# A change to a kernel

A Trainium2 kernel in raw Bass. Each change is traced through the code before it is run; then its result is given, and at the end why.

## The inputs

From the reference program:

~~~python
D_MODEL = 1024
BATCH = 1
SEQ = 512
DEPTH = 2
DEC_BATCH = 8
DEC_SEQ = 8
PAST_LEN = 1024
PAGE_SIZE = 128
N_A_LAYERS = DEPTH // 2
N_B_LAYERS = DEPTH - N_A_LAYERS
D_FF = 2816
CONV_WIDTH = 31
CONV_INNER = D_MODEL
GROUPS = ((128, 1), (512, 4), (2048, 16))
N_GROUPS = 3
HEADS_PER_GROUP = 8
HEAD_DIM = 64
ATTN_WIDTH = HEADS_PER_GROUP * HEAD_DIM
Q_WIDTH = N_GROUPS * ATTN_WIDTH
KV_WIDTH = N_GROUPS * 2 * ATTN_WIDTH
N_BUCKETS = 32
MAX_DISTANCE = 2048
QBLOCK = 128
EPS = 1e-6
NEG_INF = -1e30
kernel_name = "yoco_conformer_dilated_attn_step"
_drawn_inputs = setup_inputs
def setup_inputs(seed: int = 0) -> dict:
    key = jax.random.key(seed)
    ks = jax.random.split(key, 24)
    def nrm(k, shape, scale):
        return jax.random.normal(k, shape, jnp.float32) * scale
    def buf(w):
        return min(w, PAST_LEN)
    kvshape = (2, HEADS_PER_GROUP, HEAD_DIM)
    return {
        "x_prompt": nrm(ks[0], (BATCH, SEQ, D_MODEL), 1.0),
        "x_sample": nrm(ks[1], (DEC_BATCH, DEC_SEQ, D_MODEL), 1.0),
        "state_conv": nrm(ks[2], (N_A_LAYERS, DEC_BATCH, CONV_WIDTH - 1, CONV_INNER), 0.5),
        "cache_kv_w128": nrm(ks[3], (DEC_BATCH, buf(GROUPS[0][0])) + kvshape, 1.0),
        "cache_kv_w512": nrm(ks[4], (DEC_BATCH, buf(GROUPS[1][0])) + kvshape, 1.0),
        "cache_kv_w2048": nrm(ks[5], (DEC_BATCH, buf(GROUPS[2][0])) + kvshape, 1.0),
        "norms": 1.0 + nrm(ks[6], (DEPTH, 3, D_MODEL), 0.02),
        "ffn_w_in": nrm(ks[7], (DEPTH, 2, D_MODEL, 2 * D_FF), D_MODEL ** -0.5),
        "ffn_w_out": nrm(ks[8], (DEPTH, 2, D_FF, D_MODEL), D_FF ** -0.5),
        "conv_w_pw1": nrm(ks[9], (N_A_LAYERS, D_MODEL, 2 * CONV_INNER), D_MODEL ** -0.5),
        "conv_b_pw1": nrm(ks[10], (N_A_LAYERS, 2 * CONV_INNER), 0.02),
        "conv_w_dw": nrm(ks[11], (N_A_LAYERS, CONV_WIDTH, CONV_INNER), CONV_WIDTH ** -0.5),
        "conv_b_dw": nrm(ks[12], (N_A_LAYERS, CONV_INNER), 0.02),
        "conv_ln_g": 1.0 + nrm(ks[13], (N_A_LAYERS, CONV_INNER), 0.02),
        "conv_ln_b": nrm(ks[14], (N_A_LAYERS, CONV_INNER), 0.02),
        "conv_w_pw2": nrm(ks[15], (N_A_LAYERS, CONV_INNER, D_MODEL), CONV_INNER ** -0.5),
        "conv_b_pw2": nrm(ks[16], (N_A_LAYERS, D_MODEL), 0.02),
        "norm_kv": 1.0 + nrm(ks[17], (D_MODEL,), 0.02),
        "w_kv": nrm(ks[18], (D_MODEL, KV_WIDTH), D_MODEL ** -0.5),
        "attn_w_q": nrm(ks[19], (N_B_LAYERS, D_MODEL, Q_WIDTH), D_MODEL ** -0.5),
        "attn_w_o": nrm(ks[20], (N_B_LAYERS, ATTN_WIDTH, D_MODEL), ATTN_WIDTH ** -0.5),
        "rel_bias": nrm(ks[21], (N_BUCKETS, N_GROUPS * HEADS_PER_GROUP), 0.5),
        "norm_final": 1.0 + nrm(ks[22], (D_MODEL,), 0.02),
    }
def setup_inputs(seed=0):
    import zlib
    import numpy as np
    out = dict(_drawn_inputs(seed))
    spreads = {}
    factors = {'conv_ln_g': 4.029,
     'conv_ln_b': 4.637,
     'conv_b_pw2': 2.859,
     'norm_kv': 8.162,
     'norm_final': 8.045}
    for name, (base, spread) in spreads.items():
        noise = np.random.default_rng([zlib.crc32(name.encode()), seed]).standard_normal(out[name].shape)
        drawn = base * np.exp(spread * noise) if base else spread * noise
        out[name] = __import__('jax').numpy.asarray(drawn.astype(out[name].dtype))
    for name, factor in factors.items():
        out[name] = (out[name] * factor).astype(out[name].dtype)
    return out
~~~

## The kernel

This version passes the check below. Parts that the changes do not touch are left out, as marked.

~~~python
import concourse.bass as bass
from concourse import mybir
import numpy as np
f32, f32r = mybir.dt.float32, mybir.dt.float32r
ALU, ACT, AX = mybir.AluOpType, mybir.ActivationFunctionType, mybir.AxisListType
P = 128
D, FF, SEQ, NB, NT = 1024, 2816, 512, 8, 8
SMP = NB * NT
TOK = SEQ + SMP
HALF = TOK // 2
KD, KF = D // P, FF // P
CW = 31
# ... lines 13 to 15 left out
HEADS, HD, AW = 8, 64, 512
PAIRS = HEADS * HD // P
# ... lines 18 to 21 left out
SLOT = KF // 2 * P
# ... lines 23 to 30 left out
SC = CN + 3 * NT
_W_PHASES = ("ffn0_in", "ffn0_out", "pw1", "pw2", "ffn1_in", "ffn1_out", "kv", "ffn2_in", "ffn2_out",
             "q", "wo", "ffn3_in", "ffn3_out")
CHUNKS = dict(pw1=16, pw2=8, kv=24, q=12, wo=4, **{f"ffn{n}_in": 2 * KF for n in range(4)},
              **{f"ffn{n}_out": 2 * KD for n in range(4)})
SIZE = dict(pw1=8 * P, pw2=8 * P, kv=8 * P, q=8 * P, wo=8 * P, **{f"ffn{n}_in": 8 * P for n in range(4)},
            **{f"ffn{n}_out": SLOT for n in range(4)})
MTILES = dict(pw1=16, pw2=0, kv=0, q=12, wo=0, **{f"ffn{n}_in": 2 * KF for n in range(4)},
              **{f"ffn{n}_out": 0 for n in range(4)})
CB = {ph: sum(CHUNKS[x] for x in _W_PHASES[:n]) for n, ph in enumerate(_W_PHASES)}
MB = {ph: sum(MTILES[x] for x in _W_PHASES[:n]) for n, ph in enumerate(_W_PHASES)}
# ... lines 42 to 47 left out
def bias_onehots():
# ... lines 49 to 58 left out
    hot, bad = np.zeros((2, P, SC), np.float32), np.zeros((NT, SC), np.float32)
    for t in range(NT):
        dist = np.full(SC, -1)
# ... lines 62 to 66 left out
        for g in range(3):
            lag = t - np.arange(NT)
            dist[CN + g:SC:3] = np.where((lag >= 0) & (lag % DIL[g] == 0), lag, -1)
        top = np.full(SC, WIN[0])
        top[C1:C2], top[C2:C0] = WIN[1], WIN[2]
        ok = (dist >= 0) & (dist <= top)
        c = np.arange(SC)[ok]
        hot[t // 4, 32 * (t % 4) + bucket(dist[ok]), c] = 1.0
        bad[t, ~ok] = 1.0
    rows = np.zeros((NT, P), np.float32)
    for t in range(NT):
        for j in range(PAIRS):
            rows[t, [32 * j + t, 32 * j + NT + t]] = NEG
    return one, hot, bad, rows
PAST = 1024
class Steps:
    def __init__(self, engine, sem):
        self.engine, self.sem, self.n, self.i, self.per = engine, sem, 0, None, 0
    def mark(self, instruction):
        instruction.then_inc(self.sem, 1)
        self.n += 1
    def wait(self, back=0):
        at = self.n - back
        self.engine.wait_ge(self.sem, at if self.i is None else self.i * self.per + at)
    def loop(self, i, per):
        self.i, self.per, self.start = i, per, self.n
    def end(self, times):
        assert self.n - self.start == self.per, (self.n - self.start, self.per)
        self.n, self.i = self.start + self.per * times, None
def trunk_program(nc, I, O):
    sb0 = (nc.sbuf_usable_end - nc.sbuf_bytes_remaining + 63) // 64 * 64
    at = [sb0]
    def place(name, shape, dt=f32):
        t = nc.alloc_sbuf_tensor_at(name, shape, dt, offset=at[0])
        at[0] += (int(np.prod(shape[1:])) * 4 + 31) // 32 * 32
        return t
    xT = place("xT", [P, KD, 2, HALF])
    hH = place("hH", [P, KD, 2, HALF], f32r)
    hL = place("hL", [P, KD, 2, HALF], f32r)
    w_at = at[0]
    wst = place("wst", [P, 4, SLOT])
    wH = place("wH", [P, 2, SLOT], f32r)
    wL = place("wL", [P, 2, SLOT], f32r)
    rstd = place("rstd", [P, 2, HALF])
    par = place("par", [P, KD, NPAR])
    ident = place("ident", [P, P])
    ones = place("ones", [P, P])
    ta = place("ta", [P, 2, HALF])
    tb = place("tb", [P, 2, HALF])
    eps = place("eps", [P, 1])
    rstdT = place("rstdT", [P, 8])
    void = place("void", [P, 2])
    A0 = at[0]
    def region(*what):
        at[0] = A0
        got = [place(*w) for w in what]
        assert at[0] <= A_END, (what, at[0] - A0)
# ... lines 124 to 127 left out
    UE = 30 + SEQ + NB * (30 + NT)
    UW = UE + 2
    VW = UE - 2
    stR, ucat, cT, un, wR, wQ, id32, cH, cL = region(
        ("stR", [120, 2, D]), ("ucat", [P, KD, UW]), ("cT", [P, KD, 2, HALF]),
        ("un", [P, KD, SMP]), ("wR", [P, NQ, KD, NS]), ("wQ", [P, 4, KD, NS]), ("id32", [P, 32]),
        ("cH", [P, KD, 2, HALF], f32r), ("cL", [P, KD, 2, HALF], f32r))
    c_end = at[0]
    at[0] = c_end - 2 * KD * TOK * 4
    uV, dW = place("uV", [P, 2, 4, VW]), place("dW", [P, 2, 4, NS, 32])
    assert at[0] <= c_end
    at[0] = A0
    cst = place("cst", [SMP, 2, D])
    at[0] = A0 + 2 * D * 4
    Rsb, sbias0 = place("Rsb", [24, R_LEN]), place("sbias0", [P, SC])
    at[0] = sb0 + KD * TOK * 4
    relE, relq, E1, E2, Ebad, sel, selm = (
        place("relE", [33, 24]), place("relq", [P, 24]), place("E1", [33, R_LEN]), place("E2", [P, 2, SC]),
        place("Ebad", [NT, SC]), place("sel", [P, 2, 3, P]), place("selm", [NT, P]))
    assert at[0] <= sb0 + 3 * KD * TOK * 4
    kvst, = region(("kvst", [P, 2, TT, AW]))
    qT, oT, qc, vin, kin, bT, pT = region(
        ("qT", [P, 12, TOK]), ("oT", [P, PAIRS, 2, HALF]), ("qc", [P, 2, 3, 4, P]), ("vin", [P, 12, AW]),
        ("kin", [P, 12, P]), ("bT", [P, 2, T0W + 2 * P]), ("pT", [P, 2, 768]))
    at[0] = A0 + (12 * TOK + PAIRS * TOK) * 4
    kcB, vcB, kTs = place("kcB", [P, 9, AW]), place("vcB", [P, 9, AW]), place("kTs", [P, PAIRS, SC])
    qs, vnB, stS, oSs = place("qs", [P, 12, 32]), place("vnB", [24, AW]), place("stS", [P, 4]), place("oSs", [P, P])
    assert at[0] <= A_END
    at[0] = w_at
    vcA, vnA = place("vcA", [P, 9, AW]), place("vnA", [24, AW])
    assert at[0] <= w_at + 4 * SLOT * 4
    vc, vn = (vcA, vcB), (vnA, vnB)
    kn = [t[0:24].rearrange("p a b -> p (a b)")[:, 0:AW] for t in (ta, tb)]
    oH, oL = region(("oH", [P, PAIRS, 2, HALF], f32r), ("oL", [P, PAIRS, 2, HALF], f32r))
    H0 = sb0 + KD * TOK * 4
    at[0] = H0
    kT, sP, oS, stat = (place("kT", [P, 12, P]), place("sP", [P, 2, 768]), place("oS", [P, 4, P]),
                        place("stat", [P, 32]))
    prompt_end, at[0] = at[0], H0
    sS, ptS, sbias = place("sS", [P, SC]), place("ptS", [P, 10, P]), place("sbias", [P, SC])
    at[0] = max(at[0], prompt_end)
    kcA = place("kcA", [P, 9, AW])
    assert at[0] <= H0 + 2 * KD * TOK * 4
    kc = (kcA, kcB)
    at[0] = H0
    yg, yst = place("yg", [P, KD, 2, HALF]), place("yst", [P, 2, D])
    assert at[0] <= H0 + 2 * KD * TOK * 4
    ps = nc.alloc_psum_tensor("ps", [P, 8, 512], f32)
    def pair(p):
        return ps[:, 2 * p:2 * p + 2, 0:HALF]
    def tile(t, k):
        return t[:, k] if isinstance(k, int) else t[:, bass.ds(k, 1)].rearrange("p o a b -> p (o a) b")
    def tokens(t, k=None):
        return (t[:] if k is None else tile(t, k)).rearrange("p a b -> p (a b)")
    def column(k, row):
        return par[:, k:k + 1, row] if isinstance(k, int) else par[:, bass.ds(k, 1), row]
    def pair_queries(copy, j, h2):
        q = slice(HD * h2, HD * (h2 + 1))
        src = qT[q, :, 0:SEQ].rearrange("p (g j) (a r) -> p g j r a", g=3, r=4)
        src = src[:, :, j] if isinstance(j, int) else src[:, :, bass.ds(j, 1)].rearrange("p g o r a -> p g (o r) a")
        for g in range(3):
            nx = copy(qc[q, h2, g, :, ::-1], src[:, g])
        return nx
    rvec = nc.dram_tensor("rvec", (24, R_LEN), f32, kind="Internal").ap()
    sbd = nc.dram_tensor("sbd", (P, SC), f32, kind="Internal").ap()
    kvs = nc.dram_tensor("kvs", (TOK, 6 * AW), f32, kind="Internal").ap()
    kvs3 = kvs.rearrange("t (g x) -> (t g) x", g=3)
    names = """par_in x_in0 x_in1 bias_in st_in rvec_out sbd_out sbias_in kv_out0 kv_out1 kv_copy cache_copy
        state_copy conv_out y_out0 y_out1 w_h w_ready pe_chunk wo_even evac x_ready h_h h_ready
        sq_ready ss_done std_ready ssT_done stdT_ready silu_done act_in act_h act_ready ident_ready
        consts_ready par_t par_ready x_t b_mm b_ev sel_ready glu_done st_t st_ready u_ready u_t u_ev
        c_ready mu_mm cc_ready csq_ready var_mm lnstd_ready ln_in kv_evac wr_ready wq_in taps_ready uv_in0 uv_in1
        conv_mm cp_ready un_ready q_ready k_in v_in
        b_in0 b_in1 kt_tr kt_d kt_a qc_zero qc_a qc_d s_done s_evac sm_ready p_ready pt_done
        pt_ready pv_done o_evac ot_done ot_ready kc_in0 kc_in1 vc_in0 vc_in1 ktr ktd kta ss_mm sm2
        p2 os_ready ot2 ptr_d ptr_a ptr_mm pv2 o2 yg_ready yt y_ready dve_self act_self pool_self""".split()
    S = {n: nc.alloc_semaphore(n) for n in names}
    w_in = [nc.alloc_semaphore(f"w_in{s}") for s in range(4)]
    FB = {f"ffn{n}_in": KF * n for n in range(4)}
    HB, hn = {}, 0
    for name, k in (("ffn0_in", 8), ("pw1", 8), ("pw2", 8), ("ffn1_in", 8), ("kv", 8), ("ffn2_in", 8), ("q", 8),
                    ("wo", 4), ("ffn3_in", 8)):
        HB[name] = hn
        hn += k
    XV = dict(ffn0_in=0, pw1=1, ffn1_in=2, kv=3, ffn2_in=3, q=4, ffn3_in=5, final=6)
    GAIN = dict(ffn0_in=NORM, pw1=NORM + 1, ffn1_in=NORM + 2, kv=NORM_KV, ffn2_in=NORM + 3, q=NORM + 4,
                ffn3_in=NORM + 5, final=NORM_F)
    AFTER = dict(ffn0_out="pw1", pw2="ffn1_in", ffn1_out="kv", ffn2_out="q", wo="ffn3_in", ffn3_out="final")
    ROUND = dict(ffn0_in=1, pw1=2, ffn1_in=3, ffn2_in=4, q=5, ffn3_in=6)
    ROUNDT = dict(kv=1, final=2)
    block_cm = nc.Block()
    block = block_cm.__enter__()
    w_view = {}
    for n in range(4):
        w_view[f"ffn{n}_in"] = I["ffn_w_in"][n // 2, n % 2].rearrange("(k p) n -> p k n", p=P)
        w_view[f"ffn{n}_out"] = I["ffn_w_out"][n // 2, n % 2].rearrange("(k p) n -> p k n", p=P)
    w_view["pw1"] = I["conv_w_pw1"][0].rearrange("(k p) n -> p k n", p=P)
    w_view["pw2"] = I["conv_w_pw2"][0].rearrange("(k p) n -> p k n", p=P)
    w_view["kv"] = I["w_kv"].rearrange("(k p) n -> p k n", p=P)
    w_view["q"] = I["attn_w_q"][0].rearrange("(k p) n -> p k n", p=P)
    w_view["wo"] = I["attn_w_o"][0].rearrange("(k p) n -> p k n", p=P)
    def chunk_source(sp, ph, i, s):
# ... lines 230 to 239 left out
        if ph == "kv":
            return w[:, 2 * s:2 * s + 2, bass.ds(at_col(i * AW), AW)]
        return w[:, :, bass.ds(at_col(i * 8 * P + s * 2 * P), 2 * P)]
    @block.sync
    def _(sp):
        xp = I["x_prompt"][0].rearrange("(k p) n -> p k n", p=P)
        xs = I["x_sample"].rearrange("b t n -> (b t) n")
        def x_half(h):
            cols = slice(h * (D // 2), (h + 1) * (D // 2))
            sp.dma_start(xr[:, 0:4, cols], xp[:, :, cols]).then_inc(S[f"x_in{h}"], 16)
            sp.dma_start(xr[0:SMP, 4, cols], xs[:, cols]).then_inc(S[f"x_in{h}"], 16)
# ... lines 251 to 323 left out
        for ph in ("ffn1_in", "ffn1_out", "kv", "ffn2_in", "ffn2_out"):
# ... lines 325 to 331 left out
        sp.wait_ge(S["pe_chunk"], CB["q"])
        rt = rvec.tensor
        def pair_keys(j):
            for g in range(3):
                src = kvs[0:SEQ, 2 * g * AW + j * P:2 * g * AW + (j + 1) * P]
                src = src.rearrange("(k p) n -> p k n", p=P) if g == 0 else src.rearrange("(a r) n -> a r n", r=4)
                sp.dma_start(kin[:, 4 * g:4 * g + 4, :], src).then_inc(S["k_in"], 16)
        def head_bias(j, h2):
            for g, (off, step, col, n) in enumerate(((0, 4, 0, T0W), (R0_LEN, 1, T0W, P),
                                                     (R0_LEN + R1_LEN, 1, T0W + P, P))):
                src = bass.AP(rt, (8 * g + 2 * j + h2) * R_LEN + off, [[step, P], [1, n]])
                sp.dma_start(bT[:, h2, col:col + n], src).then_inc(S[f"b_in{h2}"], 16)
        pair_keys(0)
        head_bias(0, 0)
        head_bias(0, 1)
        for g in range(3):
            src = kvs[0:SEQ, (2 * g + 1) * AW:(2 * g + 2) * AW]
            src = src.rearrange("(k p) n -> p k n", p=P) if g == 0 else src.rearrange("(a r) n -> a r n", r=4)
            sp.dma_start(vin[:, 4 * g:4 * g + 4, :], src).then_inc(S["v_in"], 16)
        stream("q", 1)
        c512 = I["cache_kv_w512"].rearrange("b (k p) v h d -> b p k v (h d)", p=P)
        c128 = I["cache_kv_w128"].rearrange("b p v h d -> b p v (h d)")
        c2048 = I["cache_kv_w2048"].rearrange("b (k m t) v h d -> b k m t v (h d)", k=4, t=16)
        def cache_rows(b, kv):
            dst, new, sem = ((kc[b % 2], kn[b % 2], f"kc_in{b % 2}"), (vc[b % 2], vn[b % 2][:], f"vc_in{b % 2}"))[kv]
            sp.dma_start(dst[:, 0:4, :], c512[b, :, :, kv, :]).then_inc(S[sem], 16)
            for k in range(4):
                sp.dma_start(dst[:, 4 + k, :], c2048[b, k, :, 0:NT, kv, :]).then_inc(S[sem], 16)
            sp.dma_start(dst[:, 8, :], c128[b, :, kv, :]).then_inc(S[sem], 16)
            r0 = (SEQ + NT * b) * 3
            sp.dma_start(new, kvs3[r0:r0 + 24, kv * AW:(kv + 1) * AW]).then_inc(S[sem], 16)
        for j in range(1, PAIRS):
            sp.wait_ge(S["kt_tr"], 3 * j)
            pair_keys(j)
            if j == 1:
                sp.wait_ge(S["pe_chunk"], CB["wo"])
                sp.wait_ge(S["sq_ready"], 5)
                cache_rows(0, 0)
                sp.wait_ge(S["w_ready"], CB["wo"])
                cache_rows(0, 1)
            for h2 in range(2):
                sp.wait_ge(S["s_evac"], 8 * j + h2)
                head_bias(j, h2)
        sp.wait_ge(S["ot_ready"], PAIRS)
        sp.dma_start(sbias[:], sbd).then_inc(S["sbias_in"], 16)
        cache_rows(1, 0)
        cache_rows(1, 1)
        for b in range(2, NB):
            sp.wait_ge(S["ktr"], 12 * (b - 1))
            cache_rows(b, 0)
            sp.wait_ge(S["pv2"], b - 1)
            cache_rows(b, 1)
        sp.wait_ge(S["pv2"], NB - 1)
        stream("wo")
        stream("ffn3_in")
        stream("ffn3_out")
        sp.wait_ge(S["kv_copy"], 16 * 6)
        sp.wait_ge(S["cache_copy"], 16 * 24)
        sp.wait_ge(S["state_copy"], 16)
        sp.wait_ge(S["conv_out"], 16 * 9)
        for t in range(TT):
            sp.wait_ge(S["y_ready"], t + 1)
            out = S[f"y_out{t % 2}"]
            if t < 4:
                sp.dma_start(O["y_prompt"][0, t * P:(t + 1) * P, :], yst[:, t % 2, :]).then_inc(out, 16)
            else:
                sp.dma_start(O["y_sample"].rearrange("b t n -> (b t) n"), yst[0:SMP, t % 2, :]
                             ).then_inc(out, 16)
        sp.wait_ge(S["y_out0"], 16 * 3)
        sp.wait_ge(S["y_out1"], 16 * 2)
    @block.gpsimd
    def _(pool):
        me = Steps(pool, S["pool_self"])
        me.mark(nc.gpsimd.memset(ident[:], 0.0))
        me.wait()
        nc.gpsimd.affine_select(out=ident[:], in_=ident[:], compare_op=ALU.not_equal, fill=1.0, base=0,
                                pattern=[[-1, P]], channel_multiplier=1).then_inc(S["ident_ready"], 1)
        def squares(version):
            for k in range(KD):
                pool.wait_ge(S["x_ready"], KD * version + k + 1)
                if k == 0:
                    me.mark(nc.gpsimd.tensor_tensor(tokens(tb), tokens(xT, k), tokens(xT, k), ALU.mult))
                    continue
                me.mark(nc.gpsimd.tensor_tensor(tokens(ta), tokens(xT, k), tokens(xT, k), ALU.mult))
                me.wait()
                add = nc.gpsimd.tensor_tensor(tokens(tb), tokens(tb), tokens(ta), ALU.add)
                if k < KD - 1:
                    me.mark(add)
                    me.wait()
                else:
                    add.then_inc(S["sq_ready"], 1)
        def shift_cache(g, entries=range(NB), ph=None, start=0, every=0):
            for at_, b in enumerate(entries):
                if ph:
                    pool.wait_ge(S["pe_chunk"], CB[ph] + start + at_ * every)
                n = CACHE[g] - NT
                src = I[f"cache_kv_w{WIN[g]}"][b, NT:CACHE[g]].rearrange("t v h d -> t (v h d)")
                dst = O[f"kv{g}_sample"][b, 0:n].rearrange("t v h d -> t (v h d)")
                pool.dma_start(dst, src).then_inc(S["cache_copy"], 16)
# ... lines 431 to 435 left out
        pool.dma_start(O["conv_sample"][0, :, 0:CW - 1 - NT], I["state_conv"][0, :, NT:]).then_inc(S["state_copy"], 16)
# ... lines 437 to 449 left out
        me.mark(nc.gpsimd.memset(relE[32:33, :], NEG))
        me.wait()
        me.mark(nc.gpsimd.memset(sel[:], 0.0))
        me.wait()
        pool.wait_ge(S["bias_in"], 16 * 9)
        for tg in range(2):
            for t4 in range(4):
                t = 4 * tg + t4
                q = slice(32 * t4, 32 * t4 + 32)
                dst = sel[q, tg, :, :].rearrange("p g (j x) -> p g j x", j=PAIRS)[:, :, :, t:t + NT + 1:NT]
                src = relq[q, :].rearrange("p (g j x) -> p g j x", g=3, j=PAIRS)
                nx = nc.gpsimd.tensor_copy(dst.rearrange("p g j x -> p (g j) x"), src.rearrange("p g j x -> p (g j) x"))
        nx.then_inc(S["sel_ready"], 1)
        for b in range(NB):
# ... lines 464 to 466 left out
            pool.dma_start(O["conv_sample"][0, b, CW - 1 - NT:], cst[b * NT:(b + 1) * NT, 1, :]
# ... lines 468 to 471 left out
        for n in range(6):
            pool.wait_ge(S["kv_evac"], 5 * n + 10)
            cols = slice(n * AW, (n + 1) * AW)
            out = S[f"kv_out{n % 2}"]
            pool.dma_start(kvs[0:SEQ, cols].rearrange("(k p) n -> p k n", p=P), kvst[:, n % 2, 0:4, :]).then_inc(out, 16)
            pool.dma_start(kvs[SEQ:TOK, cols], kvst[0:SMP, n % 2, 4, :]).then_inc(out, 16)
        pool.wait_ge(S["kv_out0"], 16 * 6)
        pool.wait_ge(S["kv_out1"], 16 * 6)
        for g in range(3):
            keep = min(WIN[g], SEQ)
            cols = slice(2 * g * AW, 2 * (g + 1) * AW)
            pool.dma_start(O[f"kv{g}_prompt"][0].rearrange("t v h d -> t (v h d)"), kvs[SEQ - keep:SEQ, cols]
                           ).then_inc(S["kv_copy"], 16)
            pool.dma_start(O[f"kv{g}_sample"][:, CACHE[g] - NT:].rearrange("b t v h d -> b t (v h d)"),
                           kvs[SEQ:TOK, cols].rearrange("(b t) n -> b t n", t=NT)).then_inc(S["kv_copy"], 16)
# ... lines 487 to 493 left out
    def _(act):
        me = Steps(act, S["act_self"])
# ... lines 496 to 520 left out
        def ffn_in(ph):
            std(ph)
            n = CHUNKS[ph] // 4
            def body(i, last):
                for u in range(2):
# ... lines 526 to 529 left out
                    nc.scalar.activation(ta[:], ta[:], ACT.Silu).then_inc(S["silu_done"], 1)
                    split_high(i * 4 + (CB[ph] + 2 * u + 3), (2 * u + 3) % 4, size)
                    act.wait_ge(S["act_in"], f + (FB[ph] + 1))
                    nc.scalar.copy(tile(actH, f), tb[:]).then_inc(S["act_h"], 1)
# ... lines 534 to 561 left out
        for ct in range(KD):
# ... lines 563 to 566 left out
            nc.scalar.activation(tb[:], tb[:], ACT.Sigmoid, bias=column(ct, B_PW1 + 1)).then_inc(S["glu_done"], 1)
# ... lines 568 to 579 left out
        for k in range(KD):
# ... lines 581 to 583 left out
            nc.scalar.activation((ta, tb)[k % 2][:], cT[:, k], ACT.Square).then_inc(S["csq_ready"], 1)
# ... lines 585 to 587 left out
        for k in range(KD):
            act.wait_ge(S["ln_in"], k + 1)
            me.mark(nc.scalar.activation(cT[:, k], cT[:, k], ACT.Silu, scale=par[:, k:k + 1, LN_G],
                                         bias=par[:, k:k + 1, LN_B]))
            me.wait()
            nc.scalar.copy(cH[:, k], cT[:, k]).then_inc(S["h_h"], 1)
        for m in range(KD):
# ... lines 595 to 597 left out
            if m == 2:
                act.wait_ge(S["b_mm"], 2)
                for n, (a, b) in enumerate(((C1, C2), (C2, C0), (C0, SC))):
# ... lines 601 to 606 left out
        std_tokens("kv")
        with act.Fori(0, 5) as i:
            for s in range(4):
                split_high(i * 4 + (CB["kv"] + 2 + s), (s + 2) % 4, SIZE["kv"])
        for s in range(4):
            split_high(CB["kv"] + 20 + 2 + s, (s + 2) % 4, SIZE["kv"] if s < 2 else NEXT_SIZE["kv"])
# ... lines 613 to 631 left out
        def prompt_pair(j, last):
            for u in range(8):
                act.wait_ge(S["pt_done"], j * 8 + (u + 1))
                act.wait_ge(S["pv_done"], j * 8 + (u + 1))
                nc.scalar.copy(pT[:, u % 2, :], ps[:, 4:6, :].rearrange("p a b -> p (a b)")[:, 0:768]
                               ).then_inc(S["pt_ready"], 1)
# ... lines 638 to 650 left out
        with act.Fori(0, PAIRS - 1) as j:
            prompt_pair(j, False)
        prompt_pair(PAIRS - 1, True)
        def kt_copies(i, u, groups):
            for g in groups:
                act.wait_ge(S["ktr"], i * 24 + (12 * u + g + 1))
                jj, x = divmod(g, 3)
                a, n = ((C1, 512), (C2, 512), (C0, SC - C0))[x]
                nc.scalar.copy(kTs[:, jj, a:a + n], ps[:, (3, 4, 5, 7)[g % 4], 0:n]).then_inc(S["kta"], 1)
        early, late = (0, 1, 2, 3), (8, 9)
        def sample_body(i, last):
            for u in range(2):
                if not (last and u):
                    kt_copies(i, u + 1, early)
                act.wait_ge(S["sm2"], i * 2 + (u + 1))
# ... lines 666 to 680 left out
        for k in range(PAIRS):
# ... lines 682 to 691 left out
    def _(dve):
        me = Steps(dve, S["dve_self"])
# ... lines 694 to 709 left out
        def invert_std(ph):
            dve.wait_ge(S["std_ready"], ROUND[ph])
            me.mark(nc.vector.reciprocal(rstd[:], rstd[:]))
            me.wait()
        def ffn_in(ph):
# ... lines 715 to 717 left out
            def body(i, last):
                for u in range(2):
                    f = i * 2 + u
                    size = NEXT_SIZE[ph] if last and u else SIZE[ph]
                    for v in range(2):
# ... lines 723 to 725 left out
                        nc.vector.tensor_tensor((ta, tb)[v][:], pair((2 + s) % 4), rstd[:], ALU.mult
# ... lines 727 to 729 left out
                    nc.vector.tensor_tensor(tb[:], ta[:], tb[:], ALU.mult).then_inc(S["act_in"], 1)
                    dve.wait_ge(S["act_h"], f + (fb + 1))
                    nc.vector.tensor_tensor(tile(actL, f), tb[:], tile(actH, f).bitcast(f32), ALU.subtract
# ... lines 733 to 738 left out
                dve.wait_ge(S["wo_even"], m // 2 + 1)
            else:
                dve.wait_ge(S["pe_chunk"], chunk + 1)
            if ph == "pw2":
                nx = nc.vector.scalar_tensor_tensor(tile(xT, m), pair(p), column(m, B_PW2), tile(xT, m),
                                                    ALU.add, ALU.add)
            else:
                nx = nc.vector.scalar_tensor_tensor(tile(xT, m), pair(p), scale, tile(xT, m), ALU.mult, ALU.add)
            nx.then_inc(S["x_ready"], 1)
        def ffn_out(ph):
            def body(i, last):
                c, size = i * 4 + CB[ph], NEXT_SIZE[ph] if last else SIZE[ph]
                split_low(c + 2, 2, SIZE[ph])
                residual(ph, i * 2, c + 1, 0, 0.5)
                split_low(c + 3, 3, SIZE[ph])
                split_low(c + 4, 0, size)
                gain_low(AFTER[ph], i * 2)
                residual(ph, i * 2 + 1, c + 3, 1, 0.5)
                split_low(c + 5, 1, size)
                gain_low(AFTER[ph], i * 2 + 1)
            with dve.Fori(0, 3) as i:
                body(i, False)
            body(3, True)
        nc.vector.memset(void[:], 0.0).then_inc(S["evac"], 4)
        nc.vector.memset(ones[:], 1.0)
        nc.vector.memset(eps[:], EPS).then_inc(S["consts_ready"], 1)
        dve.wait_ge(S["par_t"], 1)
        nc.vector.tensor_copy(par[:], ps[:, 0, 0:KD * NPAR].rearrange("p (k n) -> p k n", k=KD)
                              ).then_inc(S["par_ready"], 1)
        for k in range(KD):
            dve.wait_ge(S["x_t"], k + 1)
            o, p = tokens(xT, k), 1 + k % 2
            nc.vector.tensor_copy(o[:, 0:SEQ], ps[:, 2 * p, 0:SEQ])
            nc.vector.tensor_copy(o[:, SEQ:TOK], ps[:, 2 * p + 1, 0:SMP]).then_inc(S["x_ready"], 1)
        split_low(0, 0, SIZE["ffn0_in"])
        dve.wait_ge(S["par_ready"], 1)
        dve.wait_ge(S["x_ready"], KD)
        for k in range(KD):
            gain_low("ffn0_in", k)
        split_low(1, 1, SIZE["ffn0_in"])
        ffn_in("ffn0_in")
        ffn_out("ffn0_out")
        invert_std("pw1")
        nc.vector.memset(ucat[:, :, 0:30], 0.0)
        nc.vector.memset(ucat[:, :, UE:UW], 0.0)
        nc.vector.memset(wR[:, NQ - 1, :, NS - 1:NS], 0.0)
# ... lines 785 to 787 left out
        nc.vector.reduce_sum(id32[:], ident[:].rearrange("p (q i) -> p i q", q=NQ), AX.X).then_inc(S["wr_ready"], 1)
# ... lines 789 to 797 left out
        def taps(n):
            for x in range(done[0], min(done[0] + n, CD * CW)):
                ct, k = divmod(x, CW)
                c, w = tokens(cT, ct), column(ct, W_DW + k)
                u, v = ucat[:, ct, k:k + SEQ], us[:, ct, :, k:k + NT]
# ... lines 803 to 808 left out
                else:
                    me.wait()
                    nc.vector.scalar_tensor_tensor(c[:, 0:SEQ], u, w, c[:, 0:SEQ], ALU.mult, ALU.add)
                    nx = nc.vector.scalar_tensor_tensor(cs, v, w, cs, ALU.mult, ALU.add)
                if k < CW - 1:
                    me.mark(nx)
# ... lines 815 to 817 left out
        for ct in range(KD):
            size = NEXT_SIZE["pw1"] if ct == KD - 1 else SIZE["pw1"]
            for v in range(2):
# ... lines 821 to 825 left out
                nc.vector.tensor_tensor((ta, tb)[v][:], pair(2 + v), rstd[:], ALU.mult).then_inc(S["evac"], 1)
# ... lines 827 to 832 left out
            a, g, w = tokens(ta), tokens(tb), column(ct, B_PW1)
            nc.vector.scalar_tensor_tensor(ucat[:, ct, 30:30 + SEQ], a[:, 0:SEQ], w, g[:, 0:SEQ], ALU.add, ALU.mult)
            nc.vector.scalar_tensor_tensor(
                us[:, ct, :, 30:30 + NT], a[:, SEQ:TOK].rearrange("p (b t) -> p b t", b=NB), w,
                g[:, SEQ:TOK].rearrange("p (b t) -> p b t", b=NB), ALU.add, ALU.mult).then_inc(S["u_ready"], 1)
        dve.wait_ge(S["u_ready"], KD)
        nc.vector.tensor_copy(un[:].rearrange("p k (b t) -> p k b t", b=NB), us[:, :, :, 30:30 + NT]
# ... lines 840 to 846 left out
        me.mark(nc.vector.reciprocal(rstd[:], rstd[:]))
        me.wait()
# ... lines 849 to 862 left out
        me.mark(nc.vector.reciprocal(rstdT[:, 0:4], rstdT[:, 0:4]))
        nc.vector.reciprocal(rstdT[0:SMP, 4:5], rstdT[0:SMP, 4:5]).then_inc(S["kv_evac"], 5)
        me.wait()
        dve.wait_ge(S["kv_evac"], 5)
        for n in range(6):
            for s in range(4):
                c = 4 * n + s + 2
                if s == 3:
                    if n >= 2:
                        dve.wait_ge(S[f"kv_out{n % 2}"], 32 * (n // 2))
                    dve.wait_ge(S["pe_chunk"], CB["kv"] + 4 * n + 4)
# ... lines 874 to 877 left out
                split_low(CB["kv"] + c, c % 4, SIZE["kv"] if c < 24 else NEXT_SIZE["kv"])
# ... lines 879 to 891 left out
        nc.vector.memset(void[:, 1:2], 0.0).then_inc(S["o_evac"], 2)
# ... lines 893 to 895 left out
        def bias_max(j, u, first=False):
# ... lines 897 to 907 left out
            me.mark(nc.vector.reduce_max(stat[:, 16 + c:17 + c], sP[:, o, :], AX.X))
            me.wait()
            nc.vector.tensor_scalar(stat[:, c:c + 1], stat[:, 16 + c:17 + c], -1.0, None, ALU.mult
                                    ).then_inc(S["sm_ready"], 1)
        def prompt_pair(j, last):
            for u in range(8):
# ... lines 914 to 916 left out
                dve.wait_ge(S["pv_done"], j * 8 + (u + 3))
                me.mark(nc.vector.reciprocal(stat[:, 24 + u:25 + u], stat[:, 8 + u:9 + u]))
                me.wait()
                nc.vector.tensor_scalar(oS[:, u // 2, HD * o:HD * (o + 1)], ps[:, 6, HD * o:HD * (o + 1)],
                                        stat[:, 24 + u:25 + u], None, ALU.mult).then_inc(S["o_evac"], 1)
# ... lines 922 to 924 left out
            dve.wait_ge(S["ot_done"], j + 1)
            ot = tokens(oT, j)[:, 0:SEQ].rearrange("p (a r) -> p r a", r=4)
            nc.vector.tensor_copy(ot, ps[:, 7, :].rearrange("p (r a) -> p r a", r=4)[:, :, ::-1]
                                  ).then_inc(S["ot_ready"], 1)
# ... lines 929 to 933 left out
        with dve.Fori(0, PAIRS - 1) as j:
            me.loop(j, 16)
            prompt_pair(j, False)
            me.end(PAIRS - 1)
        prompt_pair(PAIRS - 1, True)
        me.mark(nc.vector.memset(qs[:], 0.0))
        oTf = oT[:].rearrange("p j a b -> p j (a b)")
        def queries(i, u):
            for h2 in range(2):
                q = slice(HD * h2, HD * (h2 + 1))
                nx = nc.vector.tensor_copy(qs[q, :, NT * h2:NT * (h2 + 1)],
                                           qT[q, :, bass.ds(i * (2 * NT) + (SEQ + NT * u), NT)])
            nx.then_inc(S["q_ready"], 1)
        def kt_copies(i, u):
            for g in (4, 5, 6, 7, 10, 11):
                dve.wait_ge(S["ktr"], i * 24 + (12 * u + g + 1))
                jj, x = divmod(g, 3)
                a, n = ((C1, 512), (C2, 512), (C0, SC - C0))[x]
                nc.vector.tensor_copy(kTs[:, jj, a:a + n], ps[:, (3, 4, 5, 7)[g % 4], 0:n]).then_inc(S["ktd"], 1)
        def sample_body(i, last):
            for u in range(2):
                dve.wait_ge(S["ss_mm"], i * 2 + (u + 1))
                nc.vector.scalar_tensor_tensor(sS[:, 0:C0], ps[:, 0:2, :].rearrange("p a b -> p (a b)"), HD ** -0.5,
                                               sbias[:, 0:C0], ALU.mult, ALU.add)
                me.mark(nc.vector.scalar_tensor_tensor(sS[:, C0:SC], ps[:, 2, 0:SC - C0], HD ** -0.5, sbias[:, C0:SC],
                                                       ALU.mult, ALU.add))
                me.wait()
                me.mark(nc.vector.reduce_max(stS[:, 2:3], sS[:], AX.X))
                me.wait()
                nc.vector.tensor_scalar(stS[:, 0:1], stS[:, 2:3], -1.0, None, ALU.mult).then_inc(S["sm2"], 1)
# ... lines 964 to 967 left out
                me.mark(nc.vector.reciprocal(stS[:, 3:4], stS[:, 1:2]))
# ... lines 969 to 972 left out
                me.wait()
                nc.vector.tensor_scalar(oSs[:], ps[:, 6, 0:P], stS[:, 3:4], None, ALU.mult).then_inc(S["os_ready"], 1)
                dve.wait_ge(S["ot2"], i * 2 + (u + 1))
                for h2 in range(2):
                    q = slice(HD * h2, HD * (h2 + 1))
                    o = oTf[q, :, bass.ds(i * (2 * NT) + (SEQ + NT * u), NT)]
                    nx = nc.vector.tensor_copy(o, ps[q, 6, 2 * P:3 * P].rearrange("p (j x) -> p j x", j=PAIRS)[
                        :, :, NT * h2:NT * (h2 + 1)])
                nx.then_inc(S["o2"], 1)
        dve.wait_ge(S["sbias_in"], 16)
        me.wait()
# ... lines 984 to 993 left out
        for k in range(PAIRS):
# ... lines 995 to 1004 left out
        me.mark(nc.vector.reciprocal(rstdT[:, 0:4], rstdT[:, 0:4]))
        me.mark(nc.vector.reciprocal(rstdT[0:SMP, 4:5], rstdT[0:SMP, 4:5]))
        me.wait()
        me.wait(1)
# ... lines 1009 to 1016 left out
    def _(pe):
# ... lines 1018 to 1025 left out
        def square_sum():
            for t in range(2):
                nx = nc.tensor.matmul(ps[:, 2 + t, 0:HALF], ones[:], tb[:, t, :], start=True, stop=True)
            return nx
        def square_sum_tokens():
            t_ = tokens(tb)
# ... lines 1032 to 1079 left out
        for k in range(KD):
            nx = nc.tensor.transpose(ps[:, 0, k * NPAR:(k + 1) * NPAR], parR[:, k * P:(k + 1) * P],
                                     ident[0:NPAR, 0:NPAR])
        nx.then_inc(S["par_t"], 1)
        for k in range(KD):
# ... lines 1085 to 1089 left out
            for t in range(4):
                nc.tensor.transpose(ps[:, 2 * p, t * P:(t + 1) * P], xr[:, t, k * P:(k + 1) * P], ident[:])
            nc.tensor.transpose(ps[:, 2 * p + 1, 0:SMP], xr[0:SMP, 4, k * P:(k + 1) * P], ident[0:SMP, 0:SMP]
# ... lines 1093 to 1095 left out
        def state_tiles(half):
# ... lines 1097 to 1100 left out
            for k in range(4 * half, 4 * half + 4):
                for h in range(2):
                    c = k % 2 * 240 + h * 120
                    nx = nc.tensor.transpose(ps[:, k % 4 // 2, c:c + 120], stR[:, h, k * P:(k + 1) * P],
                                             ident[0:120, 0:120])
                if k % 2:
                    nx.then_inc(S["st_t"], 1)
        def convolve(n):
# ... lines 1109 to 1119 left out
            for k in range(NS):
                for g in range(4):
                    x = uV[:, s, g, 30 + SEQ:30 + SEQ + NB * (30 + NT) - 2]
                    x = bass.AP(x.tensor, x.offset + 4 * k, [list(x.ap[0]), [30 + NT, NB], [1, NT]])
# ... lines 1124 to 1160 left out
        for n in range(4):
            for k in range(4):
                kk = n % 2 * 4 + k
                if n < 2:
                    nx = nc.tensor.transpose(ps[0:30, 4 + n, k * P:(k + 1) * P], ucat[:, kk, SEQ:SEQ + 30], ident[:])
                else:
                    nx = nc.tensor.transpose(ps[0:SMP, 4 + n, k * P:(k + 1) * P], un[:, kk], ident[:])
# ... lines 1168 to 1184 left out
        for k in range(KD):
            pe.wait_ge(S["csq_ready"], k + 1)
            for t in range(2):
                nx = nc.tensor.matmul(ps[:, t, 0:HALF], ones[:], (ta, tb)[k % 2][:, t, :], start=k == 0,
# ... lines 1189 to 1193 left out
        for g in range(3):
            nx = sample_bias(ps[:, 5, P + g:SC - C0:3], CN + g, SC, g, 3)
# ... lines 1196 to 1210 left out
        pe.wait_ge(S["sq_ready"], XV["kv"] + 1)
        square_sum_tokens()
        for k in range(KD):
            pe.wait_ge(S["h_ready"], HB["kv"] + k + 1)
        hHf, hLf = hH[:].rearrange("p k a b -> p k (a b)"), hL[:].rearrange("p k a b -> p k (a b)")
        with pe.Fori(0, 6) as n:
            for s in range(4):
                pe.wait_ge(S["w_ready"], n * 4 + (CB["kv"] + s + 1))
                for t in range(TT):
# ... lines 1220 to 1222 left out
                    for k2 in range(2):
                        k = 2 * s + k2
                        xh, xl = hHf[:, k, t * P:t * P + r], hLf[:, k, t * P:t * P + r]
                        a, b = wH[:, s % 2, k2 * AW:(k2 + 1) * AW], wL[:, s % 2, k2 * AW:(k2 + 1) * AW]
# ... lines 1227 to 1235 left out
        def keys(j, g):
# ... lines 1237 to 1242 left out
            for x in range(4):
                nx = nc.tensor.transpose(ps[:, 7, x * P:(x + 1) * P], kin[:, 4 * g + x, :], ident[:])
# ... lines 1245 to 1261 left out
        def prompt_pair(j, last):
            for u in range(8):
                r, h2, o = u // 2, u % 2, u % 2
                pe.wait_ge(S["p_ready"], j * 8 + (u + 1))
                for x in range(6):
                    nx = nc.tensor.transpose(ps[:, 4 + x // 4, x % 4 * P:(x % 4 + 1) * P],
                                             sP[:, o, x * P:(x + 1) * P], ident[:])
# ... lines 1269 to 1273 left out
                pe.wait_ge(S["pt_ready"], j * 8 + (u + 1))
                pe.wait_ge(S["o_evac"], j * 8 + (u + 2))
                for x in range(6):
                    nx = nc.tensor.matmul(ps[:, 6, 0:P], pT[:, o, x * P:(x + 1) * P],
                                          vin[:, x if x < 4 else 4 * (x - 3) + r, bass.ds(j * P, P)],
                                          start=x == 0, stop=x == 5)
                nx.then_inc(S["pv_done"], 1)
                if u == 5 and not last:
                    keys(j + 1, 1)
                if u == 6 and not last:
                    scores(j, 8)
            pe.wait_ge(S["o_evac"], j * 8 + 10)
            for r in range(4):
                nx = nc.tensor.transpose(ps[:, 7, r * P:(r + 1) * P], oS[:, r, :], ident[:])
            nx.then_inc(S["ot_done"], 1)
        nc.tensor.transpose(ps[:, 0, 0:P], ident[:], ident[:]).then_inc(S["pv_done"], 2)
        for g in range(3):
            keys(0, g)
        scores(0, 0, first=True)
        scores(0, 1, first=True)
        pe.wait_ge(S["v_in"], 48)
        with pe.Fori(0, PAIRS - 1) as j:
            prompt_pair(j, False)
        prompt_pair(PAIRS - 1, True)
        def transposes(i, u):
            o = u % 2
            pe.wait_ge(S[f"kc_in{o}"], (i + u // 2) * 112 + 112)
            for g in range(12):
                j, x = divmod(g, 3)
                bank = (3, 4, 5, 7)[g % 4]
                if 4 <= g < 8:
                    pe.wait_ge(S["kta"], i * 12 + (6 * u + g - 3))
                elif g >= 8:
                    pe.wait_ge(S["ktd"], i * 12 + (6 * u + g - 7))
                cols = slice(j * P, (j + 1) * P)
                if x < 2:
                    for k in range(4):
                        nx = nc.tensor.transpose(ps[:, bank, k * P:(k + 1) * P], kc[o][:, 4 * x + k, cols], ident[:])
                else:
                    nc.tensor.transpose(ps[:, bank, 0:P], kc[o][:, 8, cols], ident[:])
                    nx = nc.tensor.transpose(ps[:, bank, P:P + 24], kn[o][:, cols], ident[0:24, 0:24])
                nx.then_inc(S["ktr"], 1)
        def sample_body(i, last):
            for u in range(2):
                pe.wait_ge(S["q_ready"], i * 2 + (u + 1))
                pe.wait_ge(S["ktd"], i * 12 + (6 * u + 6))
                pe.wait_ge(S["kta"], i * 12 + (6 * u + 6))
                for bank, g, a, b, c, step in (
                        (0, 1, C1, C2, 0, 1), (1, 2, C2, C0, 0, 1), (2, 0, C0, CN, 0, 1),
                        (2, 0, CN, SC, P, 3), (2, 1, CN + 1, SC, P + 1, 3), (2, 2, CN + 2, SC, P + 2, 3)):
                    for j in range(PAIRS):
                        nx = nc.tensor.matmul(ps[32 * j:32 * j + 32, bank, c:c + b - a:step], qs[:, 4 * g + j, :],
                                              kTs[:, j, a:b:step], start=True, stop=True, tile_position=(0, 32 * j))
                nx.then_inc(S["ss_mm"], 1)
                if not (last and u):
                    transposes(i, u + 1)
                pe.wait_ge(S["p2"], i * 2 + (u + 1))
                if not (last and u):
                    pe.wait_ge(S["ktd"], i * 12 + (6 * u + 12))
                    pe.wait_ge(S["kta"], i * 12 + (6 * u + 12))
                for k in range(10):
                    n = P if k < 9 else 24
                    nx = nc.tensor.transpose(ps[0:n, 3 + k // 4, k % 4 * P:(k % 4 + 1) * P], sS[:, k * P:k * P + n],
                                             ident[:])
                    if k in (3, 7, 9):
                        nx.then_inc(S["ptr_mm"], 1)
                pe.wait_ge(S[f"vc_in{u}"], i * 112 + 112)
                pe.wait_ge(S["ptr_a"], i * 4 + (2 * u + 2))
                pe.wait_ge(S["ptr_d"], i * 2 + (u + 1))
                for k in range(10):
                    n = P if k < 9 else 24
                    for j in range(PAIRS):
                        cols = slice(j * P, (j + 1) * P)
                        a = vc[u][:, k, cols] if k < 9 else vn[u][:, cols]
                        nx = nc.tensor.matmul(ps[32 * j:32 * j + 32, 6, 0:P], ptS[0:n, k, 32 * j:32 * j + 32], a,
                                              start=k == 0, stop=k == 9, tile_position=(0, 32 * j))
                nx.then_inc(S["pv2"], 1)
                pe.wait_ge(S["os_ready"], i * 2 + (u + 1))
                nc.tensor.transpose(ps[:, 6, 2 * P:3 * P], oSs[:], ident[:]).then_inc(S["ot2"], 1)
        pe.wait_ge(S["ot_ready"], PAIRS)
        transposes(0, 0)
        with pe.Fori(0, NB // 2 - 1) as i:
            sample_body(i, False)
        sample_body(NB // 2 - 1, True)
        for m in range(KD):
            s = m // 2
            pe.wait_ge(S["w_ready"], CB["wo"] + s + 1)
            if m >= 2:
                pe.wait_ge(S["x_ready"], KD * XV["ffn3_in"] + m - 1)
            for k in range(PAIRS):
                if m == 0:
                    pe.wait_ge(S["h_ready"], HB["wo"] + k + 1)
                cols = slice(k * 2 * P + m % 2 * P, k * 2 * P + m % 2 * P + P)
                nx = split_mm(halves(m % 2), wH[:, s % 2, cols], wL[:, s % 2, cols], oH[:, k], oL[:, k], k == 0,
                              k == PAIRS - 1)
            nx.then_inc(S["wo_even" if m % 2 == 0 else "pe_chunk"], 1)
        in_phase("ffn3_in")
        out_phase("ffn3_out", "ffn3_in")
# ... lines 1372 to 1376 left out
        for t in range(TT):
# ... lines 1378 to 1380 left out
            for k in range(KD):
                nx = nc.tensor.transpose(ps[0:r, 2 * (t % 2) + k // 4, k % 4 * P:(k % 4 + 1) * P],
                                         ygf[:, k, t * P:t * P + r], ident[:])
            nx.then_inc(S["yt"], 1)
    block_cm.__exit__(None, None, None)
_OUTS = (("y_prompt", (1, SEQ, D)), ("y_sample", (NB, NT, D)), ("conv_prompt", (1, 1, CW - 1, D)),
# ... lines 1387 to 1402 left out
~~~

## The check

Each version is built for the chip and then run in the instruction-level simulator with its race detector on. The run must end, and the outputs must be finite and agree with the reference within bounds. A version can fail by a data race, a semaphore race, a deadlock, NaN or inf, wrong values, a read of memory that it has not written, or a refusal by the build. The simulator fills memory that was never written with NaN and refuses most reads of bytes that still belong to an earlier tile.

## Change 1, to the kernel above

~~~diff
--- before.py
+++ after.py
@@ -759,6 +759,10 @@
             with dve.Fori(0, 3) as i:
                 body(i, False)
             body(3, True)
+        me.mark(nc.vector.memset(tb[:,0,0:1], 0.0))
+        me.wait()
+        me.mark(nc.vector.tensor_reduce(tb[:,0,0:1], ta[:].rearrange("p a b -> p (a b)")[:, 0:512], AX.X, ALU.min))
+        me.wait()
         nc.vector.memset(void[:], 0.0).then_inc(S["evac"], 4)
         nc.vector.memset(ones[:], 1.0)
         nc.vector.memset(eps[:], EPS).then_inc(S["consts_ready"], 1)
~~~

### Trace

1. The diff has one hunk. At the head of the vector block, before `nc.vector.memset(void[:], 0.0)`, it adds a memset of `tb[:,0,0:1]`, a wait on `dve_self`, a `tensor_reduce` with `ALU.min` that reads the first 512 elements per partition of `ta` and writes `tb[:,0,0:1]`, and a second wait. Semaphore `dve_self` rises by 2 in all.

2. Shapes. `TOK = 512 + 64 = 576` and `HALF = 288`. `ta` is `[P, 2, 288]`, f32, 576 elements per partition. The rearranged view sliced `[:, 0:512]` lies inside it. The output `tb[:,0,0:1]` is `[P, 1]`. Both operands are f32 in SBUF, and a reduction along the free dimension is a Vector engine operation. `tensor_reduce(out, in, axis, op)` has the same operand order as `reduce_max(stat..., sP..., AX.X)`. Nothing here points to a refusal.

3. Counting on `dve_self`. `mark` adds 1 each time, and `wait` takes `self.n`, so the waits are for 1 and then 2. Later code goes through the same `me` object. `me.loop(j, 16)` stores `self.start = self.n`, and the value waited for is `i * per + at` with `at` counted from the whole `n`, so the shift of 2 carries through. Could a literal value on `dve_self` elsewhere break? None is printed; the shift stays consistent.

4. Who writes `ta` before the reduction? The new instructions are the first of the vector program: the definitions above them (`invert_std`, `ffn_in`, `ffn_out`) emit nothing until called. The wait before the reduction concerns `dve_self` only, so no load and no other engine's result is awaited.

5. Candidates for a write of `ta` on other engines. GpSimd `squares(version)` writes `ta` at k = 1 after `pool.wait_ge(S["x_ready"], KD * version + k + 1)`, which for version 0 is `x_ready >= 2`. `x_ready` is raised by the vector block's copies after `x_t`, which come after the new lines in that block. Thus the first square into `ta` cannot precede the reduction. ScalarE's `nc.scalar.activation(ta[:], ta[:], ACT.Silu)` lies in `ffn_in` and depends on the vector product `(ta, tb)[v]`, later again. The sync block's first DMAs go to `xr`, whose placement is in omitted lines.

6. Could other tensors share the bytes of `ta`? `at[0]` moves upward through `rstd, par, ident, ones, ta, tb, eps`, and regions start at `A0`, above `void`. `vcA` and `vnA` start at `w_at` and are asserted below `w_at + 4 * SLOT * 4`, within `wst`. `kn` is a view of `ta` and `tb`, but its DMA runs in the attention phase. The relE group is asserted to end within the `hL` range. Printed lines show no earlier filler of `ta`; the `xr` line is not visible, yet even a load there would be unordered with this reduction.

7. So the reduction reads 512 words per partition of `ta` that no instruction has written. The simulator fills never-written memory with NaN, so it reads NaN and would store the minimum into `tb[:,0,0:1]`. Is this reported as a read of unwritten memory, or as NaN? The check lists a read of memory that it has not written as a failure of its own. The read of the uninitialised range is certain on every schedule and happens before any value could travel to an output.

8. Would NaN reach an output otherwise? `tb` is fully overwritten by `nc.gpsimd.tensor_tensor(tokens(tb), tokens(xT, k), tokens(xT, k), ALU.mult)` at k = 0, after `x_ready >= 1`, before any printed use of `tb`. No output depends on the value of the reduction, so the harm is the read itself.

9. Races on `tb[:,0,0:1]`: memset and reduction are ordered by the `me.wait()` between them. The GpSimd write of `tb` follows `x_ready`, whose increments sit after the second `me.wait()` on the vector queue; that wait proves the reduction complete. This pair is ordered. Against `ta`, the first GpSimd write is ordered behind the same wait.

10. Deadlock: both waits are met by the two preceding Vector instructions, and no other engine's wait count changes. `evac` and `consts_ready` are only delayed.

11. Weighing: the ordering, shapes and counts hold; the one fault is the first read of `ta`, which nothing has filled at that point, on every schedule. The memset initialises `tb`, the destination, not the source. The version is expected to stop at that reduction, as a read of unwritten memory, with a NaN report as the nearest alternative.

Verdict before the run: it reads memory that it has not written, or goes out of bounds (chance of passing: 4 in 100).

### Result

The version read memory that it had not written, or went out of bounds.

~~~text
RuntimeError: Attempt to read data for sbuf tensor ta_59 (id: 16) accessed memory that's uninitialized
~~~

## Trying a fix

Step 7 found this fault: the message's `ta_59` is `ta`, whose 512 words per partition the added `tensor_reduce` reads before any write. The memset beside it fills only `tb[:,0,0:1]`, the destination. A repair can fill `ta` ahead of the existing wait.

~~~diff
--- before.py
+++ after.py
@@ -760,4 +760,5 @@
                 body(i, False)
             body(3, True)
+        me.mark(nc.vector.memset(ta[:], 0.0))
         me.mark(nc.vector.memset(tb[:,0,0:1], 0.0))
         me.wait()
~~~

The new memset covers all 576 words of `ta` per partition, and the first wait now asks for 2 on `dve_self`, so both memsets finish before the reduction. The final wait asks for 3, and later counts follow `me.n`. GpSimd's first writes of `ta` and `tb` follow `x_ready`, raised after that wait. The remaining risk is a left-out early use of these bytes or a literal count on `dve_self`, both unlikely. Chance of passing: 94 in 100.

The patched version passed the check.

The run confirms that filling `ta` before the first wait closes the uninitialized read; the patched version was not run on a chip. The patch cures the fault and keeps all four added lines. The reduction now yields 0.0, the value its destination already holds. The fill covers 64 words per partition beyond the 512 read. The forecast's "both unlikely" for left-out early uses or a literal count was a guess; the pass showed no failure from either.

## Why change 1 failed

The rule comes from the check's statement: a version can fail by a read of memory that it has not written, whether or not an output uses the value. Before the change no instruction at this point read `ta`, and the printed readers of it come after its writers, so nothing had to fill it at the head of the vector block.

On a chip (not run) the unpatched reduction would put a leftover value in `tb[:,0,0:1]`. The k = 0 square then overwrites all of `tb`, ordered behind the second `me.wait()` through `x_ready`. No printed line uses the value, so by the code only the checker objects.

The trace in hindsight. The verdict before the run was right. Steps 4, 5 and 7 decided it and hold: no awaited writer of `ta`, `x_ready >= 2` for the first GpSimd write, and a source unwritten at the reduction.

Step 4's "the first of the vector program" rests partly on left-out lines between `me = Steps(dve, S["dve_self"])` and `invert_std`. Step 6 left the placement of `xr` open, and step 7 asked whether the report would be unwritten memory or NaN. The result settles the report as the uninitialized read. The patched version raises `dve_self` by 3 instead of 2 and passes, which agrees with step 3's view that a shift carries through. Step 8's view that no output depends on the value stands on the printed lines; the pass agrees with it but did not test it with another value.

To carry over. When a change adds an instruction, look for the first write of each source it reads and what orders that write earlier; initialising the destination does not cover the source.
